# Priming and renumbering of the buffer-free semaphores in the MoE expert loop

A Trainium2 kernel in raw Bass, reviewed for correctness before it was run.

## The reference

~~~python
import math
import jax, jax.numpy as jnp
from jax import lax
import numpy as np
D_MODEL = 1024
BATCH = 1
SEQ = 256
DEPTH = 2
DEC_BATCH = 8
DEC_SEQ = 4
PAST_LEN = 2048
PAGE_SIZE = 128
N_A_LAYERS = (DEPTH + 1) // 2
N_C_LAYERS = DEPTH // 2
HA_HEADS = 4
HA_DK = 128
HA_DV = 128
HA_FDIM = HA_HEADS * HA_DK
HA_WIDTH = HA_HEADS * HA_DV
SC_WIDTH = D_MODEL - HA_WIDTH
SC_KERNEL = 3
EVEN_IN = 2 * HA_FDIM + 2 * HA_WIDTH + 3 * SC_WIDTH
EVEN_SPLITS = (HA_FDIM, 2 * HA_FDIM, 2 * HA_FDIM + HA_WIDTH, 2 * HA_FDIM + 2 * HA_WIDTH,
               2 * HA_FDIM + 2 * HA_WIDTH + SC_WIDTH, 2 * HA_FDIM + 2 * HA_WIDTH + 2 * SC_WIDTH)
GLA_HEADS = 4
GLA_KEY = D_MODEL // 2
GLA_VAL = D_MODEL
GLA_DK = GLA_KEY // GLA_HEADS
GLA_DV = GLA_VAL // GLA_HEADS
GLA_RANK = 16
GLA_NORMALIZER = 16.0
ODD_IN = 2 * GLA_KEY + 2 * GLA_VAL + GLA_RANK
ODD_SPLITS = (GLA_KEY, 2 * GLA_KEY, 2 * GLA_KEY + GLA_VAL, 2 * GLA_KEY + 2 * GLA_VAL)
MEM_LEN = 256
MEM_HEADS = 4
MEM_HD = D_MODEL // MEM_HEADS
N_GROUPS = 4
EXP_PER_GROUP = 8
TOP_K = 2
D_EXPERT = 512
CHUNK = 64
LN_EPS = 1e-5
RMS_EPS = 1e-6
DN_ALPHA = (2.0 * DEPTH) ** 0.25
DN_BETA = (8.0 * DEPTH) ** -0.25
kernel_name = "hgrn2_conv_gla_memxattn_hmoe_step"
def layer_norm(x, g, b):
    xf = x.astype(jnp.float32)
    mu = jnp.mean(xf, axis=-1, keepdims=True)
    var = jnp.mean(jnp.square(xf - mu), axis=-1, keepdims=True)
    y = (xf - mu) * lax.rsqrt(var + LN_EPS)
    return (y * g.astype(jnp.float32) + b.astype(jnp.float32)).astype(x.dtype)
def rms_norm_swish_gate(o, w, gate):
    of = o.astype(jnp.float32)
    y = of * lax.rsqrt(jnp.mean(of * of, axis=-1, keepdims=True) + RMS_EPS) * w.astype(jnp.float32)
    return (y * jax.nn.silu(gate.astype(jnp.float32))).astype(gate.dtype)
def gated_linear_recurrence(q, k, v, log_a, s0):
    f32 = jnp.float32
    bsz, T, H, _ = q.shape
    dv = v.shape[-1]
    c = min(CHUNK, T)
    n = -(-T // c)
    pad = n * c - T
    def to_chunks(t):
        t = jnp.pad(t.astype(f32), ((0, 0), (0, pad), (0, 0), (0, 0)))
        return t.reshape(bsz, n, c, H, t.shape[-1]).transpose(1, 0, 3, 2, 4)
    causal = jnp.tril(jnp.ones((c, c), dtype=bool))[:, :, None]
    def step(S, blk):
        qb, kb, vb, ab = blk
        b = jnp.cumsum(ab, axis=2)
        diff = b[:, :, :, None, :] - b[:, :, None, :, :]
        decay = jnp.exp(jnp.where(causal, diff, -jnp.inf))
        scores = jnp.einsum('bhtd,bhsd,bhtsd->bhts', qb, kb, decay)
        o = (jnp.einsum('bhts,bhsv->bhtv', scores, vb)
             + jnp.einsum('bhtd,bhdv->bhtv', qb * jnp.exp(b), S))
        b_last = b[:, :, -1:, :]
        S = (jnp.exp(b_last[:, :, 0, :])[..., None] * S
             + jnp.einsum('bhsd,bhsv->bhdv', kb * jnp.exp(b_last - b), vb))
        return S, o
    S, o = lax.scan(step, s0.astype(f32), (to_chunks(q), to_chunks(k), to_chunks(v), to_chunks(log_a)))
    o = o.transpose(1, 0, 3, 2, 4).reshape(bsz, n * c, H, dv)[:, :T]
    return o, S
def hgrn2_mix(q, f, i, g, lb, norm_w, s0):
    bsz, T, _ = q.shape
    z = f.astype(jnp.float32)
    log_f = jnp.logaddexp(jnp.log(lb), jnp.log1p(-lb) + jax.nn.log_sigmoid(z))
    k = (1.0 - lb) * jax.nn.sigmoid(-z)
    qa = jax.nn.silu(q.astype(jnp.float32))
    o, s = gated_linear_recurrence(qa.reshape(bsz, T, HA_HEADS, HA_DK),
                                   k.reshape(bsz, T, HA_HEADS, HA_DK),
                                   i.reshape(bsz, T, HA_HEADS, HA_DV),
                                   log_f.reshape(bsz, T, HA_HEADS, HA_DK), s0)
    o = rms_norm_swish_gate(o, norm_w, g.reshape(bsz, T, HA_HEADS, HA_DV))
    return o.reshape(bsz, T, HA_WIDTH), s
def short_conv_mix(b_gate, c_gate, h, w, buf):
    u = c_gate * h
    ext = jnp.concatenate([buf.astype(u.dtype), u], axis=1)
    T = u.shape[1]
    y = ext[:, 0:T] * w[:, 0]
    for j in range(1, SC_KERNEL):
        y = y + ext[:, j:j + T] * w[:, j]
    return b_gate * y, ext[:, T:]
def gla_mix(q, k, v, g, gz, w_gk2, b_gk2, norm_w, s0):
    bsz, T, _ = q.shape
    log_a = jax.nn.log_sigmoid((gz @ w_gk2 + b_gk2).astype(jnp.float32)) / GLA_NORMALIZER
    qs = q.astype(jnp.float32) * (GLA_DK ** -0.5)
    o, s = gated_linear_recurrence(qs.reshape(bsz, T, GLA_HEADS, GLA_DK),
                                   k.reshape(bsz, T, GLA_HEADS, GLA_DK),
                                   v.reshape(bsz, T, GLA_HEADS, GLA_DV),
                                   log_a.reshape(bsz, T, GLA_HEADS, GLA_DK), s0)
    o = rms_norm_swish_gate(o, norm_w, g.reshape(bsz, T, GLA_HEADS, GLA_DV))
    return o.reshape(bsz, T, GLA_VAL), s
def memory_attention(x, mem_k, mem_v, w_mq, w_mo):
    bsz, T, _ = x.shape
    q = (x @ w_mq).reshape(bsz, T, MEM_HEADS, MEM_HD)
    s = jnp.einsum('bthd,bmhd->bhtm', q, mem_k).astype(jnp.float32) * (MEM_HD ** -0.5)
    p = jax.nn.softmax(s, axis=-1).astype(mem_v.dtype)
    o = jnp.einsum('bhtm,bmhd->bthd', p, mem_v).reshape(bsz, T, MEM_HEADS * MEM_HD)
    return o @ w_mo
def hier_moe(x, w_grp, b_grp, w_er, b_er, w_gate, w_up, w_down):
    bsz, T, D = x.shape
    xt = x.reshape(bsz * T, D)
    grp_logits = (xt @ w_grp + b_grp).astype(jnp.float32)
    grp_prob = jax.nn.softmax(grp_logits, axis=-1)
    g_sel = jnp.argmax(grp_logits, axis=-1)
    g_w = jnp.take_along_axis(grp_prob, g_sel[:, None], axis=-1)
    e_logits = (jnp.einsum('nd,gde->nge', xt, w_er) + b_er).astype(jnp.float32)
    e_logits = jnp.take_along_axis(e_logits, g_sel[:, None, None], axis=1)[:, 0]
    top_v, top_i = lax.top_k(e_logits, TOP_K)
    top_w = jax.nn.softmax(top_v, axis=-1) * g_w
    e_w = jnp.sum(jax.nn.one_hot(top_i, EXP_PER_GROUP, dtype=jnp.float32) * top_w[..., None], axis=1)
    combine = (jax.nn.one_hot(g_sel, N_GROUPS, dtype=jnp.float32)[:, :, None]
               * e_w[:, None, :]).astype(x.dtype)
    out = jnp.zeros_like(xt)
    for gi in range(N_GROUPS):
        hid = (jax.nn.silu(jnp.einsum('nd,edf->nef', xt, w_gate[gi]))
               * jnp.einsum('nd,edf->nef', xt, w_up[gi]))
        out = out + jnp.einsum('nef,efd->nd', hid * combine[:, gi, :, None], w_down[gi])
    return out.reshape(bsz, T, D)
def trunk(x, s_hgrn, s_conv, s_gla, mem_k, mem_v,
          w_in_a, lb_a, conv_w, gnorm_a, w_out_a, w_in_c, w_gk2, b_gk2, gnorm_c, w_out_c,
          w_mq, w_mo, ln_g, ln_b, w_grp, b_grp, w_er, b_er, w_gate, w_up, w_down):
    lb = jnp.cumsum(jax.nn.softmax(lb_a.astype(jnp.float32), axis=0), axis=0)
    lb = lb - lb[0]
    new_hgrn, new_conv, new_gla = [], [], []
    for l in range(DEPTH):
        j = l // 2
        if l % 2 == 0:
            q, f, i, g, bg, cg, h = jnp.split(x @ w_in_a[j], EVEN_SPLITS, axis=-1)
            o_a, s_a = hgrn2_mix(q, f, i, g, lb[j], gnorm_a[j], s_hgrn[j])
            o_b, buf = short_conv_mix(bg, cg, h, conv_w[j], s_conv[j])
            mix = jnp.concatenate([o_a, o_b], axis=-1) @ w_out_a[j]
            new_hgrn.append(s_a)
            new_conv.append(buf)
        else:
            q, k, v, g, gz = jnp.split(x @ w_in_c[j], ODD_SPLITS, axis=-1)
            o_c, s_c = gla_mix(q, k, v, g, gz, w_gk2[j], b_gk2[j], gnorm_c[j], s_gla[j])
            mix = o_c @ w_out_c[j]
            new_gla.append(s_c)
        x = layer_norm(DN_ALPHA * x + mix, ln_g[l, 0], ln_b[l, 0])
        x = layer_norm(DN_ALPHA * x + memory_attention(x, mem_k[l], mem_v[l], w_mq[l], w_mo[l]),
                       ln_g[l, 1], ln_b[l, 1])
        x = layer_norm(DN_ALPHA * x + hier_moe(x, w_grp[l], b_grp[l], w_er[l], b_er[l],
                                               w_gate[l], w_up[l], w_down[l]),
                       ln_g[l, 2], ln_b[l, 2])
    return x, jnp.stack(new_hgrn), jnp.stack(new_conv), jnp.stack(new_gla)
def setup_inputs(seed: int = 0) -> dict:
    key = jax.random.key(seed)
    ks = iter(jax.random.split(key, 40))
    def nrm(shape, scale):
        return jax.random.normal(next(ks), shape, jnp.float32) * scale
    d_in = D_MODEL ** -0.5
    return {
        "x_prompt": nrm((BATCH, SEQ, D_MODEL), 1.0),
        "x_sample": nrm((DEC_BATCH, DEC_SEQ, D_MODEL), 1.0),
        "state_hgrn": nrm((N_A_LAYERS, DEC_BATCH, HA_HEADS, HA_DK, HA_DV), 0.5),
        "state_conv": nrm((N_A_LAYERS, DEC_BATCH, SC_KERNEL - 1, SC_WIDTH), 0.5),
        "state_gla": nrm((N_C_LAYERS, DEC_BATCH, GLA_HEADS, GLA_DK, GLA_DV), 0.3),
        "cache_mem_k": nrm((DEPTH, DEC_BATCH, MEM_LEN, MEM_HEADS, MEM_HD), 1.0),
        "cache_mem_v": nrm((DEPTH, DEC_BATCH, MEM_LEN, MEM_HEADS, MEM_HD), 1.0),
        "mem_prompt": nrm((BATCH, MEM_LEN, D_MODEL), 1.0),
        "w_in_a": nrm((N_A_LAYERS, D_MODEL, EVEN_IN), d_in),
        "lb_a": nrm((N_A_LAYERS, HA_FDIM), 0.5),
        "conv_w": nrm((N_A_LAYERS, SC_WIDTH, SC_KERNEL), SC_KERNEL ** -0.5),
        "gnorm_a": 1.0 + nrm((N_A_LAYERS, HA_DV), 0.02),
        "w_out_a": nrm((N_A_LAYERS, HA_WIDTH + SC_WIDTH, D_MODEL), (HA_WIDTH + SC_WIDTH) ** -0.5 * DN_BETA),
        "w_in_c": nrm((N_C_LAYERS, D_MODEL, ODD_IN), d_in),
        "w_gk2": nrm((N_C_LAYERS, GLA_RANK, GLA_KEY), GLA_RANK ** -0.5),
        "b_gk2": nrm((N_C_LAYERS, GLA_KEY), 0.1),
        "gnorm_c": 1.0 + nrm((N_C_LAYERS, GLA_DV), 0.02),
        "w_out_c": nrm((N_C_LAYERS, GLA_VAL, D_MODEL), GLA_VAL ** -0.5 * DN_BETA),
        "w_mq": nrm((DEPTH, D_MODEL, MEM_HEADS * MEM_HD), d_in),
        "w_mk": nrm((DEPTH, D_MODEL, MEM_HEADS * MEM_HD), d_in),
        "w_mv": nrm((DEPTH, D_MODEL, MEM_HEADS * MEM_HD), d_in),
        "w_mo": nrm((DEPTH, MEM_HEADS * MEM_HD, D_MODEL), (MEM_HEADS * MEM_HD) ** -0.5 * DN_BETA),
        "ln_g": 1.0 + nrm((DEPTH, 3, D_MODEL), 0.02),
        "ln_b": nrm((DEPTH, 3, D_MODEL), 0.02),
        "w_grp": nrm((DEPTH, D_MODEL, N_GROUPS), d_in),
        "b_grp": nrm((DEPTH, N_GROUPS), 0.01),
        "w_er": nrm((DEPTH, N_GROUPS, D_MODEL, EXP_PER_GROUP), d_in),
        "b_er": nrm((DEPTH, N_GROUPS, EXP_PER_GROUP), 0.01),
        "w_gate": nrm((DEPTH, N_GROUPS, EXP_PER_GROUP, D_MODEL, D_EXPERT), d_in),
        "w_up": nrm((DEPTH, N_GROUPS, EXP_PER_GROUP, D_MODEL, D_EXPERT), d_in),
        "w_down": nrm((DEPTH, N_GROUPS, EXP_PER_GROUP, D_EXPERT, D_MODEL), D_EXPERT ** -0.5 * DN_BETA),
    }
def reference(x_prompt, x_sample, state_hgrn, state_conv, state_gla, cache_mem_k, cache_mem_v, mem_prompt,
              w_in_a, lb_a, conv_w, gnorm_a, w_out_a, w_in_c, w_gk2, b_gk2, gnorm_c, w_out_c,
              w_mq, w_mk, w_mv, w_mo, ln_g, ln_b, w_grp, b_grp, w_er, b_er, w_gate, w_up, w_down):
    bsz = x_prompt.shape[0]
    mlen = mem_prompt.shape[1]
    mk_p = jnp.einsum('bmd,ldk->lbmk', mem_prompt, w_mk).reshape(DEPTH, bsz, mlen, MEM_HEADS, MEM_HD)
    mv_p = jnp.einsum('bmd,ldk->lbmk', mem_prompt, w_mv).reshape(DEPTH, bsz, mlen, MEM_HEADS, MEM_HD)
    z_hgrn = jnp.zeros((N_A_LAYERS, bsz, HA_HEADS, HA_DK, HA_DV), jnp.float32)
    z_conv = jnp.zeros((N_A_LAYERS, bsz, SC_KERNEL - 1, SC_WIDTH), x_prompt.dtype)
    z_gla = jnp.zeros((N_C_LAYERS, bsz, GLA_HEADS, GLA_DK, GLA_DV), jnp.float32)
    y_prompt, hgrn_p, conv_p, gla_p = trunk(
        x_prompt, z_hgrn, z_conv, z_gla, mk_p, mv_p,
        w_in_a, lb_a, conv_w, gnorm_a, w_out_a, w_in_c, w_gk2, b_gk2, gnorm_c, w_out_c,
        w_mq, w_mo, ln_g, ln_b, w_grp, b_grp, w_er, b_er, w_gate, w_up, w_down)
    y_sample, hgrn_s, conv_s, gla_s = trunk(
        x_sample, state_hgrn, state_conv, state_gla, cache_mem_k, cache_mem_v,
        w_in_a, lb_a, conv_w, gnorm_a, w_out_a, w_in_c, w_gk2, b_gk2, gnorm_c, w_out_c,
        w_mq, w_mo, ln_g, ln_b, w_grp, b_grp, w_er, b_er, w_gate, w_up, w_down)
    return (y_prompt, y_sample, hgrn_p, conv_p, gla_p, mk_p, mv_p, hgrn_s, conv_s, gla_s)
_drawn_inputs = setup_inputs
def setup_inputs(seed=0):
    import zlib
    import numpy as np
    out = dict(_drawn_inputs(seed))
    spreads = {}
    factors = {'gnorm_a': 4.667, 'gnorm_c': 21.471, 'b_grp': 8.0, 'b_er': 4.056}
    for name, (base, spread) in spreads.items():
        noise = np.random.default_rng([zlib.crc32(name.encode()), seed]).standard_normal(out[name].shape)
        drawn = base * np.exp(spread * noise) if base else spread * noise
        out[name] = __import__('jax').numpy.asarray(drawn.astype(out[name].dtype))
    for name, factor in factors.items():
        out[name] = (out[name] * factor).astype(out[name].dtype)
    return out
~~~

## The kernel before

This version passed the check below.

Parts that the change does not touch are left out, as marked.

~~~python
from contextlib import ExitStack
import concourse.bass as bass
from concourse import mybir
ALU = mybir.AluOpType
ACT = mybir.ActivationFunctionType
AX = mybir.AxisListType
F32 = mybir.dt.float32
I32 = mybir.dt.int32
P = 128
class Steps:
    def __init__(self, eng, own, base=0):
        self.eng, self.own, self.base, self.n, self.told = eng, own, base, 0, {}
    def step(self, ins):
        self.n += 1
        ins.then_inc(self.own, 1)
        self.eng.wait_ge(self.own, self.base + self.n)
    def tell(self, ins, sem, base=0):
        self.told[sem.name] = self.told.get(sem.name, 0) + 1
        ins.then_inc(sem, 1)
        self.eng.wait_ge(sem, base + self.told[sem.name])
def build(nc, I, O):
    _, SEQ, D = I["x_prompt"].shape
    DB, DS, _ = I["x_sample"].shape
    NA, _, HEADS, DK, HDV = I["state_hgrn"].shape
    NC_, GDV = I["state_gla"].shape[0], I["state_gla"].shape[4]
    DEPTH, _, MEM, MH, MHD = I["cache_mem_k"].shape
    GROUPS, EPG, _, DE = I["w_gate"].shape[1:]
    CW = I["conv_w"].shape[1]
    NE = GROUPS * EPG
    KC = D // P
    NS = DB * DS
    NT = SEQ + NS
    PT_ = SEQ // P
    ROWS = [P] * PT_ + [NS]
    TT = len(ROWS)
    HALF = 512
    SLOTS = 6
    CAP = 64
    PAIRS = NE // 2
    LEVELS = 8
    SL = 3
    MT_ = MEM // P
    RANK = I["w_gk2"].shape[1]
    ALPHA = (2.0 * DEPTH) ** 0.25
    LN_EPS, RMS_EPS = 1e-5, 1e-6
    assert NA == 1 and NC_ == 1 and DEPTH == 2 and PT_ == 2 and DK == P and DS == 4 and D == 1024
    DVC = [HDV // P, GDV // P]
# ... lines 48 to 50 left out
    with ctx:
        sems = {}
        def S(name):
            if name not in sems:
                sems[name] = ctx.enter_context(nc.semaphore(name))
            return sems[name]
        def sb(name, shape, dt=F32):
            return ctx.enter_context(nc.sbuf_tensor(name, shape, dt))
# ... lines 59 to 66 left out
        W = sb("W", [P, SLOTS, KC * HALF])
        X = sb("X", [P, TT, D])
        XT = sb("XT", [P, KC, NT])
        GB = sb("GB", [P, 2, D])
# ... lines 71 to 79 left out
        mv = sb("mv", [P, 4])
        small = sb("small", [P, 16, 4])
        rev = sb("rev", [P, EPG])
        rounds = sb("rounds", [1, 1], I32)
        SCR_WORDS = nc.sbuf_bytes_remaining // 4 - 8
        scr = sb("scr", [P, SCR_WORDS])
        ps = ctx.enter_context(nc.psum_tensor("ps", [P, 8, HALF], F32))
# ... lines 87 to 101 left out
        MIX = []
# ... lines 103 to 126 left out
        QT, KTP, VP = r.take(KC, NT), r.take(KC, MEM), r.take(MT_, D)
        KV = [r.take(MT_, D) for _ in range(3)]
        KT0 = r.take(KC, MEM)
        at = r.at
        PR = r.take(MH, MEM)
        PRT = r.take(MT_, MH * P)
        r.at = at
        KT = [KT0, r.take(KC, MEM)]
        SS, SST = r.take(MEM), r.take(MT_, P)
        OA = XT
        r = Region()
        LG, OHG, GE = r.take(TT, GROUPS + NE), r.take(TT, GROUPS), r.take(TT, GROUPS)
        SEL, OH1, OH2, WE8, AS8 = (r.take(TT, EPG) for _ in range(5))
        EM, THR = r.take(TT, GROUPS, EPG), r.take((NT - 1) // CAP)
        ASG, CMB, KEY, _ = r.take(TT, NE), r.take(TT, NE), r.take(TT, NE), None
        PG, PW, PWT = r.take(TT, 2, CAP), r.take(TT, 2, CAP), r.take(NT)
        XG, SG, H = r.take(KC, P), r.take(4, CAP), [r.take(4, CAP) for _ in range(2)]
        Y, ACC = r.take(D), r.take(TT, D)
# ... lines 145 to 147 left out
        F = HEADS * DK
# ... lines 149 to 163 left out
        UNIT = {u[:2]: n for n, u in enumerate(units) if u}
# ... lines 165 to 211 left out
        LNS = 3 * DEPTH
# ... lines 213 to 261 left out
        def _(pool):
# ... lines 263 to 270 left out
            for lv in range(1, LEVELS):
                B = 1 << lv
# ... lines 273 to 352 left out
        def _(pe):
# ... lines 354 to 538 left out
                        for c in range(2):
                            at = (2 * h + c) * NS + b * DS
                            for i2 in range(MT_):
                                last = mm(ps[:, 5, at:at + DS], KV[i % 3][:, i2, (2 * h + c) * P:(2 * h + c + 1) * P],
                                          SST[:, i2, (b * MH + h) * DS:(b * MH + h + 1) * DS], start=(i2 == 0), stop=(i2 == MT_ - 1))
                    last.then_inc(S("pv_done"), 1)
                for t in range(PT_):
                    pe.wait_ge(S("pr_ready"), count_at("pr_ready", l, t + 1))
                    for i in range(MT_):
                        for h in range(MH):
                            last = tr(ps[:, 6 + i, h * P:(h + 1) * P], PR[:, h, i * P:(i + 1) * P], ident[:])
                    last.then_inc(S("prt_ps"), 1)
                    pe.wait_ge(S("prt_sb"), count_at("prt_sb", l, t + 1))
                    for k in range(KC):
                        for i in range(MT_):
                            last = mm(ps[:, 2 * t + k // 4, (k % 4) * P:(k % 4 + 1) * P], VP[:, i, k * P:(k + 1) * P],
                                      PRT[:, i, (k // 2) * P:(k // 2 + 1) * P], start=(i == 0), stop=(i == MT_ - 1))
                    last.then_inc(S("po_ps"), 1)
                pe.wait_ge(S("oa_ready"), count_at("oa_ready", l, 3))
            def moe(l):
                pe.wait_ge(S("router_in"), 16 * (GROUPS + 3) * (l + 1))
                for t in range(TT):
                    for k in range(KC):
                        last = mm(ps[0:ROWS[t], 0, t * 64:t * 64 + GROUPS + NE], XT[:, k, cols(t)], router_w[:, k, :],
                                  start=(k == 0), stop=(k == KC - 1))
                last.then_inc(S("logits"), 1)
                pe.wait_ge(S("assigned"), count_at("assigned", l, 1))
                for t in range(TT):
                    for u in range(t + 1):
                        last = mm(ps[:, 1, t * NE:(t + 1) * NE], upper[:] if u == t else ones[:], ASG[:, u, :],
                                  start=(u == 0), stop=(u == t))
                for u in range(TT):
                    last = mm(ps[:, 1, TT * NE:(TT + 1) * NE], ones[:], ASG[:, u, :], start=(u == 0), stop=(u == TT - 1))
                last.then_inc(S("ranks"), 1)
                pe.wait_ge(S("rounds_known"), count_at("rounds_known", l, 1))
                rm1 = pe.value_load(rounds[0:1, 0:1], min_val=0, max_val=4)
                def scatter(it):
                    for n in range(2 * TT):
                        t, j = n // 2, n % 2
                        if n >= 2:
                            pe.wait_ge(S(f"acc{l}"), it * (2 * TT) + (n - 1))
                        last = mm(ps[0:ROWS[t], 7 - n % 2, :], PWT[:, cols(t)], Y[:, j * HALF:(j + 1) * HALF], start=True, stop=True)
                        last.then_inc(S(f"scat{l}"), 1)
                with pe.Fori(0, rm1 + 1) as rd:
                    with pe.Fori(0, PAIRS) as p:
                        it = rd * PAIRS + p
                        pe.wait_ge(S(f"pg_part{l}"), it * TT + TT)
                        for k in range(KC):
                            for t in range(TT):
                                last = mm(ps[:, k // 4, (k % 4) * P:(k % 4 + 1) * P], X[0:ROWS[t], t, k * P:(k + 1) * P],
                                          PG[0:ROWS[t], t, :, :].rearrange("p j c -> p (j c)"), start=(t == 0), stop=(t == TT - 1))
                            if k == 3:
                                last.then_inc(S(f"xg_ps0{l}"), 1)
                        last.then_inc(S(f"xg_ps1{l}"), 1)
                        pe.wait_ge(S(f"y_sb{l}"), it + 1)
                        pe.wait_ge(S(f"pwt_sb{l}"), it + 1)
                        scatter(it)
                        pe.wait_ge(S(f"acc{l}"), it * (2 * TT) + 2 * TT)
                        pe.wait_ge(S(f"pw_part{l}"), it * TT + TT)
                        for t in range(TT):
                            last = tr(ps[:, 6, cols(t)], PW[0:ROWS[t], t, :, :].rearrange("p j c -> p (j c)"), ident[0:ROWS[t], 0:ROWS[t]])
                        last.then_inc(S(f"pwt_ps{l}"), 1)
                        pe.wait_ge(S(f"xg_a{l}"), it + 1)
                        pe.wait_ge(S(f"xg_d{l}"), it + 1)
                        for j in range(2):
                            for n, name in enumerate(("gate", "up")):
                                s = 2 * j + n
                                pe.wait_ge(S((f"sg{l}", f"h_ready{l}")[n]), it * 2 + j)
                                pe.wait_ge(S(f"e_in{l}_{s}"), 16 * (it + 1))
                                w = W[:, s, :].rearrange("p (k n) -> p k n", k=KC)
                                for f in range(DE // P):
                                    for k in range(KC):
                                        last = mm(ps[:, 2 + n, f * CAP:(f + 1) * CAP], w[:, k, f * P:(f + 1) * P],
                                                  XG[:, k, j * CAP:(j + 1) * CAP], start=(k == 0), stop=(k == KC - 1))
                                last.then_inc(S(f"{name}_done{l}"), 1)
                        for j in range(2):
                            pe.wait_ge(S(f"e_in{l}_{4 + j}"), 16 * (it + 1))
                            pe.wait_ge(S(f"h_ready{l}"), it * 2 + j + 1)
                            w = W[:, 4 + j, :].rearrange("p (k n) -> p k n", k=DE // P)
                            for n in range(2):
                                for f in range(DE // P):
                                    last = mm(ps[j * CAP:(j + 1) * CAP, 4 + n, :], H[j][:, f, :], w[:, f, n * HALF:(n + 1) * HALF],
                                              start=(f == 0), stop=(f == DE // P - 1))
                            last.then_inc(S(f"down_done{l}"), 1)
                pe.wait_ge(S(f"y_sb{l}"), rm1 * PAIRS + (PAIRS + 1))
                pe.wait_ge(S(f"pwt_sb{l}"), rm1 * PAIRS + (PAIRS + 1))
                scatter(rm1 * PAIRS + PAIRS)
                pe.wait_ge(S(f"acc{l}"), rm1 * (PAIRS * 2 * TT) + (PAIRS + 1) * 2 * TT)
            pe.wait_ge(S("consts"), 1)
            mm(ps[:, 0, 0:P], ones[:], upper[:], start=True, stop=True).then_inc(S("iota_ps"), 1)
            run_jobs(("xt", 0))
            for l in range(DEPTH):
                run_jobs(("in", l))
                mixer(l)
                project_out(l, MIX[l]["o"], "out", 1 + 3 * l)
                run_jobs(("mem", l))
                attention(l)
                project_out(l, OA, "mo", 2 + 3 * l)
                run_jobs(("xt", 2 + 3 * l))
                moe(l)
                if l + 1 < DEPTH:
                    run_jobs(("xt", 3 + 3 * l))
        @block.scalar
        def _(act):
            st = Steps(act, S("act_step"))
            fn = act.activation
            def load_gb(inst):
                l, n = (inst - 1) // 3, (inst - 1) % 3
                if inst > 1:
                    act.wait_ge(S("ln_done"), 3 * (inst - 1))
                act.dma_start(GB[:, 0, :], I["ln_g"][l, n].partition_broadcast(P)).then_inc(S("gb_in"), 16)
                act.dma_start(GB[:, 1, :], I["ln_b"][l, n].partition_broadcast(P)).then_inc(S("gb_in"), 16)
            def empty_jobs(stage, before=None):
                for n, (kind, name, c) in jobs[stage]:
                    act.wait_ge(S("pipe_full"), n + 1)
                    bank = ps[:, 6 + n % 2, :]
                    l = stage[1]
                    m = MIX[l] if l < 2 else None
                    full = bank[:, 0:NT]
                    if kind == "xt":
                        src = bank.rearrange("p (k t) -> p k t", k=4)[:, :, 0:ROWS[name]]
                        ins = fn(XT[:, 4 * c:4 * c + 4, cols(name)], src, ACT.Copy)
                    elif kind == "feat" and name[:2] == "mq":
                        ins = fn(QT[:, 4 * int(name[2]) + c, :], full, ACT.Copy, scale=float(MHD) ** -0.5)
                    elif kind == "feat" and name in ("bg", "cg", "h"):
                        ins = fn(m["conv"][("bg", "cg", "h").index(name)][:, c, :], full, ACT.Copy)
                    elif kind == "feat" and name == "f":
                        ins = fn(m["b"][:, c, :], full, ACT.Copy)
                    elif kind == "feat" and name == "q" and l == 0:
                        ins = fn(m["q"][:, c, :], full, ACT.Silu)
                    elif kind == "feat" and name == "q":
                        ins = fn(m["q"][:, c, :], full, ACT.Copy, scale=float(DK) ** -0.5)
                    elif kind == "feat" and name == "k":
                        ins = fn(m["k"][:, c, :], full, ACT.Copy)
                    elif kind == "feat":
                        ins = fn(m["g"][:, 4 * (name == "g1") + c, :], full, ACT.Silu)
                    elif kind == "gz":
                        ins = fn(gz[:], bank[0:RANK, 0:NT], ACT.Copy)
                    elif kind == "gk":
                        ins = fn(m["b"][:, c, :], full, ACT.Identity, bias=bgk2[:, c:c + 1])
                    elif kind == "tok":
                        at = HALF * (name == "v1")
                        ins = fn(m["v"][0:ROWS[c], c, at:at + HALF], bank[0:ROWS[c], :], ACT.Copy)
                    elif kind == "mt":
                        memT = KV[1].rearrange("p i d -> p (i d)").rearrange("p (k m) -> p k m", k=KC)
# ... lines 684 to 703 left out
                    st.step(fn(m["qd"], m["b"][:, h, :], ACT.Exp))
                    st.step(fn(m["dec"], m["dec"], ACT.Exp))
                    st.tell(fn(m["kd"], m["kd"], ACT.Exp), S("ex_ready"))
                    act.wait_ge(S("ktok_ps"), count_at("ktok_ps", l, h + 1))
                    st.step(fn(m["ktok"][:, 0:PT_, :], ps[:, 5, 0:PT_ * P].rearrange("p (t c) -> p t c", t=PT_), ACT.Copy))
                    st.tell(fn(m["ktok"][0:NS, PT_, :], ps[0:NS, 5, PT_ * P:(PT_ + 1) * P], ACT.Copy), S("ktok"))
                    act.wait_ge(S("s_ps"), count_at("s_ps", l, h + 1))
                    st.tell(fn(m["s1"], ps[:, 7, 0:dvc * P], ACT.Copy), S("s1_ready"))
                    act.wait_ge(S("o_ps"), count_at("o_ps", l, h + 1))
                    for c in range(dvc):
                        ins = fn(m["sq"][:, c, :], ps[:, 5 + c, 0:NT], ACT.Square)
                        if c < dvc - 1:
                            st.step(ins)
                    st.tell(ins, S("sq_ready"))
                    act.wait_ge(S("ms_ready"), count_at("ms_ready", l, h + 1))
                    st.tell(fn(m["rs"], m["rs"], ACT.Sqrt), S("root"))
            def norm(inst):
                for t in range(TT):
                    act.wait_ge(S("var_ready"), 3 * (inst - 1) + t + 1)
                    st.tell(fn(mv[0:ROWS[t], 2:3], mv[0:ROWS[t], 2:3], ACT.Sqrt), S("std_ready"))
            def attention(l):
                def keys(n, dst):
                    for j in range(2):
                        act.wait_ge(S("kt_full"), count_at("kt_full", l, 4 * n + j + 1))
                        st.tell(fn(dst[:, 2 * j:2 * j + 2, :].rearrange("p c m -> p (c m)"), ps[:, j, :], ACT.Copy), S("kt_a"))
                keys(0, KTP)
                empty_jobs(("xt", 1 + 3 * l))
                load_gb(2 + 3 * l)
                empty_jobs(("mq", l))
                for b in range(DB):
                    if b >= 2:
                        act.wait_ge(S("ssc"), count_at("ssc", l, b - 1))
                    keys(b + 1, KT[b % 2])
                act.wait_ge(S("ssc"), count_at("ssc", l, DB))
                st.tell(fn(SST.rearrange("p i c -> p (i c)"), ps[:, 4, 0:MEM], ACT.Copy), S("ss_sb"))
                act.wait_ge(S("smax"), count_at("smax", l, 1))
                st.tell(fn(SS, ps[:, 5, 0:MEM], ACT.Exp, bias=small[:, 0, 0:1], accum_out=small[:, 1, 0:1]), S("sexp"))
                act.wait_ge(S("spt_ps"), count_at("spt_ps", l, 1))
                st.tell(fn(SST.rearrange("p i c -> p (i c)"), ps[:, 4, 0:MEM], ACT.Copy), S("spt_sb"))
                for t in range(PT_):
                    act.wait_ge(S("pmax"), count_at("pmax", l, t + 1))
                    for h in range(MH):
                        ins = fn(PR[:, h, :], ps[:, 2 * t + h // 2, (h % 2) * MEM:(h % 2 + 1) * MEM], ACT.Exp,
                                 bias=small[:, 2, h:h + 1], accum_out=small[:, 3, h:h + 1])
                        if h < MH - 1:
                            st.step(ins)
                    st.tell(ins, S("pexp"))
                    act.wait_ge(S("prt_ps"), count_at("prt_ps", l, t + 1))
                    st.step(fn(PRT[:, 0, :], ps[:, 6, :], ACT.Copy))
                    st.tell(fn(PRT[:, 1, :], ps[:, 7, :], ACT.Copy), S("prt_sb"))
                    if t == 0:
                        act.wait_ge(S("pv_done"), count_at("pv_done", l, DB))
                        st.tell(fn(OA[:, :, SEQ:NT], ps[:, 5, 0:KC * NS].rearrange("p (k t) -> p k t", k=KC), ACT.Copy), S("oa_ready"))
                    act.wait_ge(S("po_ps"), count_at("po_ps", l, t + 1))
                    st.step(fn(OA[:, 0:4, cols(t)], ps[:, 2 * t, :].rearrange("p (k t) -> p k t", k=4), ACT.Copy))
                    st.tell(fn(OA[:, 4:8, cols(t)], ps[:, 2 * t + 1, :].rearrange("p (k t) -> p k t", k=4), ACT.Copy), S("oa_ready"))
            def moe(l):
                act.wait_ge(S("gdiff"), count_at("gdiff", l, 1))
                st.step(fn(GE, GE, ACT.Exp))
                st.tell(fn(small[:, 6, 0:TT], small[:, 6, 0:TT], ACT.Exp), S("gexp"))
                act.wait_ge(S("rounds_known"), count_at("rounds_known", l, 1))
                rm1 = act.value_load(rounds[0:1, 0:1], min_val=0, max_val=4)
                with act.Fori(0, rm1 + 1) as rd:
                    with act.Fori(0, PAIRS) as p:
                        it = rd * PAIRS + p
                        act.wait_ge(S(f"xg_ps0{l}"), it + 1)
                        fn(XG[:, 0:4, :].rearrange("p k c -> p (k c)"), ps[:, 0, :], ACT.Copy).then_inc(S(f"xg_a{l}"), 1)
                        act.wait_ge(S(f"pwt_ps{l}"), it + 1)
                        fn(PWT, ps[:, 6, 0:NT], ACT.Copy).then_inc(S(f"pwt_sb{l}"), 1)
                        for j in range(2):
                            act.wait_ge(S(f"gate_done{l}"), it * 2 + (j + 1))
                            act.wait_ge(S(f"h_ready{l}"), it * 2 + j)
                            fn(SG.rearrange("p f c -> p (f c)"), ps[:, 2, 0:4 * CAP], ACT.Silu).then_inc(S(f"sg{l}"), 1)
                        act.wait_ge(S(f"down_done{l}"), it * 2 + 2)
                        fn(Y, ps[:, 4:6, :].rearrange("p j n -> p (j n)"), ACT.Copy).then_inc(S(f"y_sb{l}"), 1)
            load_gb(1)
            empty_jobs(("xt", 0))
            for l in range(DEPTH):
                empty_jobs(("in", l))
                mixer(l)
                norm(1 + 3 * l)
                empty_jobs(("mem", l))
                attention(l)
                norm(2 + 3 * l)
                empty_jobs(("xt", 2 + 3 * l))
                load_gb(3 + 3 * l)
                moe(l)
                norm(3 + 3 * l)
                if l + 1 < DEPTH:
                    empty_jobs(("xt", 3 + 3 * l))
                    load_gb(4 + 3 * l)
        @block.vector
        def _(dve):
            st = Steps(dve, S("dve_step"))
            step, tell = st.step, st.tell
            tt, ts, stt, cp, red = (dve.tensor_tensor, dve.tensor_scalar, dve.scalar_tensor_tensor,
                                    dve.tensor_copy, dve.tensor_reduce)
            def bc(ap, *shape):
                return ap.to_broadcast(list(shape))
            def conv(m):
                bg, cg, hh = m["conv"]
                up, us, C = m["up"], m["us"], CW // P
                dve.wait_ge(S("pipe_free"), number(("in", 0), "h"))
                step(dve.memset(up[:, :, 0:2], 0.0))
                dve.wait_ge(S("conv_ps"), 1)
                for c in range(C):
                    step(tt(up[:, c, 2:], cg[:, c, 0:SEQ], hh[:, c, 0:SEQ], ALU.mult))
                    step(tt(us[:, c, :, 2:], cg[:, c, SEQ:].rearrange("p (b t) -> p b t", b=DB),
                            hh[:, c, SEQ:].rearrange("p (b t) -> p b t", b=DB), ALU.mult))
                    step(cp(us[:, c, :, 0:2], ps[:, 0, c * 16:(c + 1) * 16].rearrange("p (b j) -> p b j", b=DB)))
                step(cp(conv_tail[:, :, 0:2], up[:, :, SEQ:SEQ + 2]))
                for c in range(C - 1):
                    step(cp(conv_tail[:, c, 2:].rearrange("p (b j) -> p b j", b=DB), us[:, c, :, DS:DS + 2]))
                tell(cp(conv_tail[:, C - 1, 2:].rearrange("p (b j) -> p b j", b=DB), us[:, C - 1, :, DS:DS + 2]), S("conv_u"))
                dve.wait_ge(S("small_in"), 16 * 6)
                for c in range(C):
                    for y, u, gate in ((m["o"][:, HEADS + c, 0:SEQ], lambda j: up[:, c, j:j + SEQ], bg[:, c, 0:SEQ]),
                                       (m["o"][:, HEADS + c, SEQ:].rearrange("p (b t) -> p b t", b=DB), lambda j: us[:, c, :, j:j + DS],
                                        bg[:, c, SEQ:].rearrange("p (b t) -> p b t", b=DB))):
                        step(ts(y, u(0), convw[:, c, 0:1], None, ALU.mult))
                        step(stt(y, u(1), convw[:, c, 1:2], y, ALU.mult, ALU.add))
                        step(stt(y, u(2), convw[:, c, 2:3], y, ALU.mult, ALU.add))
                        step(tt(y, y, gate, ALU.mult))
                dve.wait_ge(S("conv_ps"), 2)
                tell(cp(conv_tok, ps[0:2 + 2 * DB, 1, :]), S("conv_out"))
            def halves(x, lv, upto):
                v = x[:, 0:upto].rearrange("p (n two h) -> p n two h", two=2, h=(1 << lv) // 2)
                return v[:, :, 0, :], v[:, :, 1, :]
            def mixer(l):
                m, dvc = MIX[l], DVC[l]
                nv = dvc * P
                dv = nv
                if l == 0:
                    conv(m)
                z = m["b"]
                dve.wait_ge(S("pipe_free"), number(("in", l)))
                dve.wait_ge(S("softplus"), count_at("softplus", l, 1))
                zf, tf = (x.rearrange("p h t -> p (h t)") for x in (z, m["tmp"]))
                if l == 0:
# ... lines 843 to 852 left out
                for h in range(HEADS):
# ... lines 854 to 881 left out
                    for t in range(TT):
                        R, L, C = ROWS[t], (LEVELS if t < PT_ else SL), ROWS[t]
# ... lines 884 to 919 left out
            def norm(inst, src=None):
                dve.wait_ge(S("gb_in"), 32 * inst)
                i = 2 * ((inst - 1) // 3) + ((inst - 1) % 3)
                for t in range(TT):
                    R = ROWS[t]
# ... lines 925 to 943 left out
            def attention(l):
# ... lines 945 to 949 left out
                for b in range(DB):
                    if b >= 2:
                        dve.wait_ge(S("ssc"), count_at("ssc", l, b - 1))
                    keys(b + 1, KT[b % 2])
                dve.wait_ge(S("ss_rows"), count_at("ss_rows", l, 1))
                step(red(small[:, 0, 1:2], ps[:, 5, 0:MEM], AX.X, ALU.max))
                tell(ts(small[:, 0, 0:1], small[:, 0, 1:2], -1.0, None, ALU.mult), S("smax"))
                dve.wait_ge(S("sexp"), count_at("sexp", l, 1))
                step(dve.reciprocal(small[:, 1, 1:2], small[:, 1, 0:1]))
                tell(ts(SS, SS, small[:, 1, 1:2], None, ALU.mult), S("sp_ready"))
                for t in range(PT_):
                    dve.wait_ge(S("psc"), count_at("psc", l, t + 1))
                    step(red(small[:, 4, 0:MH], ps[:, 2 * t:2 * t + 2, :].rearrange("p a (b m) -> p (a b) m", m=MEM), AX.X, ALU.max))
                    tell(ts(small[:, 2, 0:MH], small[:, 4, 0:MH], -1.0, None, ALU.mult), S("pmax"))
                    dve.wait_ge(S("pexp"), count_at("pexp", l, t + 1))
                    step(dve.reciprocal(small[:, 5, 0:MH], small[:, 3, 0:MH]))
                    tell(tt(PR, PR, bc(small[:, 5, 0:MH].unsqueeze(2), P, MH, MEM), ALU.mult), S("pr_ready"))
            def one_hot(dst, src, mx, n):
                step(red(mx, src, AX.X, ALU.max))
                step(tt(dst, src, bc(mx.unsqueeze(2), P, TT, n), ALU.is_equal))
                step(tt(dst, dst, bc(rev[:, 0:n].unsqueeze(1), P, TT, n), ALU.mult))
                step(red(small[:, 15, 0:TT], dst, AX.X, ALU.max))
                step(tt(dst, dst, bc(small[:, 15, 0:TT].unsqueeze(2), P, TT, n), ALU.is_equal))
            def moe(l):
                gm, m1, m2, dif, gw, w1, w2 = (small[:, n, 0:TT] for n in (4, 5, 7, 6, 8, 9, 10))
                dve.wait_ge(S("memv_out"), 16 * (l + 1))
                dve.wait_ge(S("router_in"), 16 * (GROUPS + 3) * (l + 1))
                step(dve.memset(LG, 0.0))
                dve.wait_ge(S("logits"), count_at("logits", l, 1))
                for t in range(TT):
                    R = ROWS[t]
                    step(tt(LG[0:R, t, :], ps[0:R, 0, t * 64:t * 64 + GROUPS + NE], router_b[0:R, :], ALU.add))
                one_hot(OHG, LG[:, :, 0:GROUPS], gm, GROUPS)
                step(tt(GE, LG[:, :, 0:GROUPS], bc(gm.unsqueeze(2), P, TT, GROUPS), ALU.subtract))
                for t in range(TT):
                    step(tt(EM[:, t, :, :], LG[:, t, GROUPS:].rearrange("p (g e) -> p g e", g=GROUPS),
                            bc(OHG[:, t, :].unsqueeze(2), P, GROUPS, EPG), ALU.mult))
                    step(red(SEL[:, t, :], EM[:, t, :, :].rearrange("p g e -> p e g"), AX.X, ALU.add))
                one_hot(OH1, SEL, m1, EPG)
                flat = [x.rearrange("p t e -> p (t e)") for x in (SEL, OH1)]
                step(stt(flat[0], flat[1], -3.0e38, flat[0], ALU.mult, ALU.add))
                one_hot(OH2, SEL, m2, EPG)
                tell(tt(dif, m2, m1, ALU.subtract), S("gdiff"))
                dve.wait_ge(S("gexp"), count_at("gexp", l, 1))
                step(red(gw, GE, AX.X, ALU.add))
                step(ts(w1, dif, 1.0, None, ALU.add))
                step(tt(w1, w1, gw, ALU.mult))
                step(dve.reciprocal(w1, w1))
                step(tt(w2, w1, dif, ALU.mult))
                step(tt(AS8, OH1, OH2, ALU.add))
                step(tt(OH1, OH1, bc(w1.unsqueeze(2), P, TT, EPG), ALU.mult))
                step(tt(OH2, OH2, bc(w2.unsqueeze(2), P, TT, EPG), ALU.mult))
                step(tt(WE8, OH1, OH2, ALU.add))
                step(tt(OHG, OHG, bc(valid[:].unsqueeze(2), P, TT, GROUPS), ALU.mult))
                for t in range(TT):
                    og = bc(OHG[:, t, :].unsqueeze(2), P, GROUPS, EPG)
                    for dst, src in ((ASG, AS8), (CMB, WE8)):
                        step(tt(dst[:, t, :].rearrange("p (g e) -> p g e", g=GROUPS), og, bc(src[:, t:t + 1, :], P, GROUPS, EPG), ALU.mult))
                step(dve.memset(ACC, 0.0))
                tell(dve.memset(small[:, 15, :], 0.0), S("assigned"))
                dve.wait_ge(S("ranks"), count_at("ranks", l, 1))
                step(red(small[:, 11, 0:1], ps[:, 1, TT * NE:(TT + 1) * NE], AX.X, ALU.max))
                step(ts(THR, iota[:, 1:1 + (NT - 1) // CAP], float(CAP), small[:, 11, 0:1], ALU.mult, ALU.is_lt))
                step(red(small[:, 12, 0:1], THR, AX.X, ALU.add))
                asg, key = ASG.rearrange("p t e -> p (t e)"), KEY.rearrange("p t e -> p (t e)")
                step(stt(key, ps[:, 1, 0:TT * NE], 1.0, asg, ALU.add, ALU.mult))
                step(ts(key, key, -1.0, None, ALU.add))
                tell(dve.memset(PWT, 0.0), S(f"pwt_sb{l}"))
                tell(dve.memset(Y, 0.0), S(f"y_sb{l}"))
                tell(cp(rounds[:], small[0:1, 12, 0:1]), S("rounds_known"))
                rm1 = dve.value_load(rounds[0:1, 0:1], min_val=0, max_val=4)
                io = bc(iota[:, 0:CAP].unsqueeze(1), P, 2, CAP)
                with dve.Fori(0, rm1 + 1) as rd:
                    with dve.Fori(0, PAIRS) as p:
                        it = rd * PAIRS + p
                        dve.wait_ge(S(f"xg_ps1{l}"), it)
                        dve.wait_ge(S(f"pwt_ps{l}"), it)
                        for t in range(TT):
                            k2 = KEY[:, t, bass.ds(p * 2, 2)].unsqueeze(2)
                            tt(PG[:, t, :, :], io, bc(k2, P, 2, CAP), ALU.is_equal).then_inc(S(f"pg_part{l}"), 1)
                        dve.wait_ge(S(f"pg_part{l}"), it * TT + TT)
                        for t in range(TT):
                            w2e = CMB[:, t, bass.ds(p * 2, 2)].unsqueeze(2)
                            tt(PW[:, t, :, :], PG[:, t, :, :], bc(w2e, P, 2, CAP), ALU.mult).then_inc(S(f"pw_part{l}"), 1)
                        dve.wait_ge(S(f"xg_ps1{l}"), it + 1)
                        cp(XG[:, 4:8, :].rearrange("p k c -> p (k c)"), ps[:, 1, :]).then_inc(S(f"xg_d{l}"), 1)
                        for n in range(2 * TT):
                            t, j = n // 2, n % 2
                            dve.wait_ge(S(f"scat{l}"), it * (2 * TT) + (n + 1))
                            a = ACC[0:ROWS[t], t, j * HALF:(j + 1) * HALF]
                            tt(a, a, ps[0:ROWS[t], 7 - n % 2, :], ALU.add).then_inc(S(f"acc{l}"), 1)
                        for j in range(2):
                            dve.wait_ge(S(f"sg{l}"), it * 2 + (j + 1))
                            dve.wait_ge(S(f"up_done{l}"), it * 2 + (j + 1))
                            tt(H[j].rearrange("p f c -> p (f c)"), SG.rearrange("p f c -> p (f c)"), ps[:, 3, 0:4 * CAP],
                               ALU.mult).then_inc(S(f"h_ready{l}"), 1)
                    ts(key, key, -float(CAP), None, ALU.add).then_inc(S(f"round_end{l}"), 1)
                    dve.wait_ge(S(f"round_end{l}"), rd + 1)
                for n in range(2 * TT):
                    t, j = n // 2, n % 2
                    dve.wait_ge(S(f"scat{l}"), rm1 * (PAIRS * 2 * TT) + (PAIRS * 2 * TT + n + 1))
                    a = ACC[0:ROWS[t], t, j * HALF:(j + 1) * HALF]
                    tt(a, a, ps[0:ROWS[t], 7 - n % 2, :], ALU.add).then_inc(S(f"acc{l}"), 1)
                dve.wait_ge(S(f"acc{l}"), rm1 * (PAIRS * 2 * TT) + (PAIRS + 1) * 2 * TT)
            dve.wait_ge(S("iota_ps"), 1)
            step(cp(iota[:], ps[:, 0, 0:P]))
            tell(ts(rev[:], iota[:, 0:EPG], -1.0, float(EPG), ALU.mult, ALU.add), S("iota_ready"))
            for l in range(DEPTH):
                mixer(l)
                norm(1 + 3 * l)
                attention(l)
                norm(2 + 3 * l)
                moe(l)
                norm(3 + 3 * l, ACC)
_INS = ["x_prompt", "x_sample", "state_hgrn", "state_conv", "state_gla", "cache_mem_k", "cache_mem_v", "mem_prompt",
        "w_in_a", "lb_a", "conv_w", "gnorm_a", "w_out_a", "w_in_c", "w_gk2", "b_gk2", "gnorm_c", "w_out_c",
        "w_mq", "w_mk", "w_mv", "w_mo", "ln_g", "ln_b", "w_grp", "b_grp", "w_er", "b_er", "w_gate", "w_up", "w_down"]
def kernel(**inputs):
    import numpy as _np
    import concourse.bacc as _bacc
    from concourse.bass_utils import run_bass_kernel_spmd as _run
    nc = _bacc.Bacc("TRN2", target_bir_lowering=False, num_devices=1)
    arrays, I, O = {}, {}, {}
    for name in _INS:
        a = _np.ascontiguousarray(inputs[name])
        arrays[f"in_{name}"] = a
        I[name] = nc.dram_tensor(f"in_{name}", a.shape, mybir.dt.from_np(a.dtype), kind="ExternalInput").ap()
    like = {k: inputs[k].shape for k in _INS}
    depth, _, mem, mh, mhd = like["cache_mem_k"]
    outs = [
        ("y_prompt", like["x_prompt"]), ("y_sample", like["x_sample"]),
        ("hgrn_p", (like["state_hgrn"][0], 1) + tuple(like["state_hgrn"][2:])),
        ("conv_p", (like["state_conv"][0], 1) + tuple(like["state_conv"][2:])),
        ("gla_p", (like["state_gla"][0], 1) + tuple(like["state_gla"][2:])),
        ("mem_k", (depth, 1, mem, mh, mhd)), ("mem_v", (depth, 1, mem, mh, mhd)),
        ("hgrn_s", like["state_hgrn"]), ("conv_s", like["state_conv"]), ("gla_s", like["state_gla"]),
    ]
    for name, shape in outs:
        O[name] = nc.dram_tensor(f"out_{name}", tuple(shape), F32, kind="ExternalOutput").ap()
    build(nc, I, O)
    r = _run(nc, [arrays], core_ids=[0])
    return tuple(r.results[0][f"out_{name}"] for name, _ in outs)
~~~

## The change

In the expert loop, four semaphores (`xg_ps1`, `pwt_ps`, `sg`, `h_ready`) tell a producer that a buffer is free again, and their first wait used to ask for zero. The change has the vector engine give each of them one increment before the loop, as `pwt_sb` and `y_sb` already receive, so that the first trip waits for a real "free" signal. Every wait on these four counts is raised by one to match. The order of the work and the arithmetic stay as they were.

~~~diff
--- before.py
+++ after.py
@@ -602,9 +602,9 @@
                         pe.wait_ge(S(f"xg_d{l}"), it + 1)
                         for j in range(2):
                             for n, name in enumerate(("gate", "up")):
                                 s = 2 * j + n
-                                pe.wait_ge(S((f"sg{l}", f"h_ready{l}")[n]), it * 2 + j)
+                                pe.wait_ge(S((f"sg{l}", f"h_ready{l}")[n]), it * 2 + (j + 1))
                                 pe.wait_ge(S(f"e_in{l}_{s}"), 16 * (it + 1))
                                 w = W[:, s, :].rearrange("p (k n) -> p k n", k=KC)
                                 for f in range(DE // P):
                                     for k in range(KC):
@@ -612,9 +612,9 @@
                                                   XG[:, k, j * CAP:(j + 1) * CAP], start=(k == 0), stop=(k == KC - 1))
                                 last.then_inc(S(f"{name}_done{l}"), 1)
                         for j in range(2):
                             pe.wait_ge(S(f"e_in{l}_{4 + j}"), 16 * (it + 1))
-                            pe.wait_ge(S(f"h_ready{l}"), it * 2 + j + 1)
+                            pe.wait_ge(S(f"h_ready{l}"), it * 2 + (j + 2))
                             w = W[:, 4 + j, :].rearrange("p (k n) -> p k n", k=DE // P)
                             for n in range(2):
                                 for f in range(DE // P):
                                     last = mm(ps[j * CAP:(j + 1) * CAP, 4 + n, :], H[j][:, f, :], w[:, f, n * HALF:(n + 1) * HALF],
@@ -767,13 +767,13 @@
                     with act.Fori(0, PAIRS) as p:
                         it = rd * PAIRS + p
                         act.wait_ge(S(f"xg_ps0{l}"), it + 1)
                         fn(XG[:, 0:4, :].rearrange("p k c -> p (k c)"), ps[:, 0, :], ACT.Copy).then_inc(S(f"xg_a{l}"), 1)
-                        act.wait_ge(S(f"pwt_ps{l}"), it + 1)
+                        act.wait_ge(S(f"pwt_ps{l}"), it + 2)
                         fn(PWT, ps[:, 6, 0:NT], ACT.Copy).then_inc(S(f"pwt_sb{l}"), 1)
                         for j in range(2):
                             act.wait_ge(S(f"gate_done{l}"), it * 2 + (j + 1))
-                            act.wait_ge(S(f"h_ready{l}"), it * 2 + j)
+                            act.wait_ge(S(f"h_ready{l}"), it * 2 + (j + 1))
                             fn(SG.rearrange("p f c -> p (f c)"), ps[:, 2, 0:4 * CAP], ACT.Silu).then_inc(S(f"sg{l}"), 1)
                         act.wait_ge(S(f"down_done{l}"), it * 2 + 2)
                         fn(Y, ps[:, 4:6, :].rearrange("p j n -> p (j n)"), ACT.Copy).then_inc(S(f"y_sb{l}"), 1)
             load_gb(1)
@@ -1013,34 +1013,36 @@
                 step(red(small[:, 12, 0:1], THR, AX.X, ALU.add))
                 asg, key = ASG.rearrange("p t e -> p (t e)"), KEY.rearrange("p t e -> p (t e)")
                 step(stt(key, ps[:, 1, 0:TT * NE], 1.0, asg, ALU.add, ALU.mult))
                 step(ts(key, key, -1.0, None, ALU.add))
+                for n, free in enumerate(("xg_ps1", "pwt_ps", "sg", "h_ready")):
+                    tell(dve.memset(small[:, 13, n:n + 1], 0.0), S(f"{free}{l}"))
                 tell(dve.memset(PWT, 0.0), S(f"pwt_sb{l}"))
                 tell(dve.memset(Y, 0.0), S(f"y_sb{l}"))
                 tell(cp(rounds[:], small[0:1, 12, 0:1]), S("rounds_known"))
                 rm1 = dve.value_load(rounds[0:1, 0:1], min_val=0, max_val=4)
                 io = bc(iota[:, 0:CAP].unsqueeze(1), P, 2, CAP)
                 with dve.Fori(0, rm1 + 1) as rd:
                     with dve.Fori(0, PAIRS) as p:
                         it = rd * PAIRS + p
-                        dve.wait_ge(S(f"xg_ps1{l}"), it)
-                        dve.wait_ge(S(f"pwt_ps{l}"), it)
+                        dve.wait_ge(S(f"xg_ps1{l}"), it + 1)
+                        dve.wait_ge(S(f"pwt_ps{l}"), it + 1)
                         for t in range(TT):
                             k2 = KEY[:, t, bass.ds(p * 2, 2)].unsqueeze(2)
                             tt(PG[:, t, :, :], io, bc(k2, P, 2, CAP), ALU.is_equal).then_inc(S(f"pg_part{l}"), 1)
                         dve.wait_ge(S(f"pg_part{l}"), it * TT + TT)
                         for t in range(TT):
                             w2e = CMB[:, t, bass.ds(p * 2, 2)].unsqueeze(2)
                             tt(PW[:, t, :, :], PG[:, t, :, :], bc(w2e, P, 2, CAP), ALU.mult).then_inc(S(f"pw_part{l}"), 1)
-                        dve.wait_ge(S(f"xg_ps1{l}"), it + 1)
+                        dve.wait_ge(S(f"xg_ps1{l}"), it + 2)
                         cp(XG[:, 4:8, :].rearrange("p k c -> p (k c)"), ps[:, 1, :]).then_inc(S(f"xg_d{l}"), 1)
                         for n in range(2 * TT):
                             t, j = n // 2, n % 2
                             dve.wait_ge(S(f"scat{l}"), it * (2 * TT) + (n + 1))
                             a = ACC[0:ROWS[t], t, j * HALF:(j + 1) * HALF]
                             tt(a, a, ps[0:ROWS[t], 7 - n % 2, :], ALU.add).then_inc(S(f"acc{l}"), 1)
                         for j in range(2):
-                            dve.wait_ge(S(f"sg{l}"), it * 2 + (j + 1))
+                            dve.wait_ge(S(f"sg{l}"), it * 2 + (j + 2))
                             dve.wait_ge(S(f"up_done{l}"), it * 2 + (j + 1))
                             tt(H[j].rearrange("p f c -> p (f c)"), SG.rearrange("p f c -> p (f c)"), ps[:, 3, 0:4 * CAP],
                                ALU.mult).then_inc(S(f"h_ready{l}"), 1)
                     ts(key, key, -float(CAP), None, ALU.add).then_inc(S(f"round_end{l}"), 1)
~~~

## The check

The check is the build for the chip, then a run in the instruction-level simulator with its race detector on. The run must end, and the outputs must be finite and agree with the reference within bounds. The ways it can end:

A. it passes
B. a data race: two accesses to the same memory (SBUF, PSUM or DRAM) that nothing orders, a PSUM bank conflict among them
C. a semaphore race: a wait that different increments can meet, or an increment or clear that is not ordered with a wait and can change what the wait sees
D. deadlock or hang: instructions wait on each other for ever, whether the build finds the cycle, the simulator stops, or the run times out
E. NaN or inf turns up in an output or on the way
F. wrong values: finite, but they differ from the reference by more than the check allows
G. a read of memory that was never written or still holds another tile's data, or an access out of bounds
H. the build refuses the kernel: no space, an operand or instruction that the hardware rules do not allow, or a check of the builder such as low-precision accumulation
I. the chip stops the program with an error

## The review, before the run

**Completeness of the renumbering.** This is the first risk, since one missed wait becomes one event too weak.
- `xg_ps1`: PE increments once per trip. DVE waits `it + 1` before rewriting PG and `it + 2` before copying bank 1.
- `pwt_ps`: PE increments once per trip. DVE waits `it + 1` before rewriting PG and PW. ACT waits `it + 2` before reading bank 6.
- `sg`: ACT increments twice per trip. PE waits `it * 2 + (j + 1)` before refilling the gate bank. DVE waits `it * 2 + (j + 2)` before reading SG.
- `h_ready`: DVE increments twice per trip. PE waits `+ (j + 1)` before the up matmuls and `+ (j + 2)` before down. ACT waits `+ (j + 1)` before overwriting SG.

That is eight wait statements in the shown code, and all are raised by exactly one. `xg_ps0`, `xg_a`, `xg_d`, `gate_done`, `up_done`, `down_done`, `acc`, `scat`, `pg_part` and `pw_part` are not primed and not shifted.

**Names.** `f"{free}{l}"` gives `xg_ps10`, `pwt_ps0`, `sg0`, `h_ready0` for l = 0, the same strings the loop uses. `xg_ps0{l}` gives `xg_ps00` and `xg_ps01`, so nothing collides. The names carry the layer, so layer 1 starts from zero and is primed again. `told` is 1 for each.

**First trip, it = 0.** After priming all four stand at 1.
- DVE passes `xg_ps1 >= 1` and `pwt_ps >= 1`, then writes PG.
- PE raises `xg_ps1` to 2 and DVE's copy at `it + 2` proceeds.
- The transpose raises `pwt_ps` to 2 and ACT's PWT copy proceeds.
- Gate j = 0 passes `sg >= 1`, and up j = 0 passes `h_ready >= 1`.
- ACT passes `h_ready >= 1`, writes SG, and `sg` becomes 2.
- DVE passes `sg >= 2`, writes H[0], and `h_ready` becomes 2.
- Gate j = 1 needs `sg >= 2`, and up j = 1 needs `h_ready >= 2`.
- Down 0 needs 2 and down 1 needs 3.

At it = 1 the counts are `xg_ps1` = `pwt_ps` = 2 and `sg` = `h_ready` = 3. The waits ask for 2 and 3. The offset stays at one across the `rd` loop because `it = rd * PAIRS + p` is continuous.

**Two engines incrementing one semaphore.** `sg` is now incremented by DVE and ACT, and `xg_ps1` and `pwt_ps` by DVE and PE. Each priming `tell` waits for its own completion before `rounds_known` is sent. PE and ACT wait for `rounds_known` before entering the loop. No PE or ACT increment can therefore stand in for the priming one. The earlier version already does this with `pwt_sb` and `y_sb`.

**Buffers and banks.**
- SG is overwritten only after the previous product is counted in `h_ready`.
- Bank 2 is refilled only after the Silu, and bank 3 only after the multiply.
- PG is rewritten after `xg_ps1` of the previous trip, and PW after `pwt_ps`.
- Bank 6 is shared by scatter and transpose. It is still held by `acc` on the PE side and by `pwt_sb` before the next scatter.
- H[j] is rewritten only after `up_done` of the next trip, which PE issues after the earlier down matmuls.

Each ordering equals the previous one in real events.

**Deadlock.** The primes depend only on DVE's own small memsets, so no new cycle appears.

**Memory and shapes.** `small` is `[P, 16, 4]`, and `small[:, 13, n:n+1]` for n = 0..3 is in range. No shown code uses row 13. The MoE uses rows 4 to 12 and 15. These are plain fp32 SBUF writes.

**Limits.** At most 5 rounds of 16 pairs give 80 trips, so `h_ready` reaches 161, below `scat` at 486. The new wait values are simple register expressions like those already present. No semaphore is added.

**Numerics.** Nothing changes. KEY, PWT and Y are untouched by the primes.

**Least trust.** The omitted sync and pool code deserves it. A wait there on one of the four names would now be one too weak, as would a live value kept in row 13. Weight slots are naturally released by `gate_done`, `up_done` and `down_done`, which did not move.

Chances: A 94%, B 2%, C 1.5%, D 1%, E 0.2%, F 0.7%, G 0.2%, H 0.3%, I 0.1%.

Forecast: A.

## The result

The version passed the check.

## Which parts matter

Each of these was run through the same check:

- the change without its part at lines 771 to 775 (from `act.wait_ge(S(f"pwt_ps{l}"), it + 1)`) of the kernel before: failed with a data race ("RaceCondition: Single-core race (core 0) / READ(scr) without proper synchronization with prior op WRITE(scr) which is Activation instruction #163, but this READ is only synchronized with Activation instructions through #161. / Prior Instruction I-4349 : ACT Activation wait:S[pwt_ps0]>=R[Activation_tmp_4344] out=[dt.float32@scr_set+1408:[[17967, 128], [1, 288]]] in=[dt.float32@ps_set+3072:[[4096, 128], [1, 288]], 0, 1, 0] func=ActivationFunctionType.Copy  update:S[pwt_sb0]++1")
- the change without its part at lines 1025 to 1026 (from `dve.wait_ge(S(f"xg_ps1{l}"), it)`) of the kernel before: passed the check
- the change without its part at lines 1034 to 1042 (from `dve.wait_ge(S(f"xg_ps1{l}"), it + 1)`) of the kernel before: failed with a data race ("PsumBankConflict: PSUM bank conflict (core 0): PE WRITE(ps) and the earlier DVE READ(ps) both use PSUM bank 1, partitions 0-31, and nothing orders them: the earlier instruction is DVE instruction #400 and engine PE is only synchronized with DVE instructions through #396. Two engines may not access one 2048-byte PSUM bank within the same 32-partition quadrant at the same time, reads included and whether or not their bytes overlap (here partitions 0-127 on DVE and 0-127 on PE): the bank is one single-ported RAM per partition and the hardware does not arbit")

## Why

The four free semaphores gain one increment each before the loop, and all eight waits on them rise by one. After `it` full trips, `xg_ps1` and `pwt_ps` stand at `it + 1` and `sg` and `h_ready` at `it * 2 + 1`. Each raised wait therefore asks for the same real event as before. Two runs with a part left out show waits where the extra one is needed, and a third shows a pair where it is not.

**PWT copy on ACT.** In one trip PE runs `scatter(it)`, which reads PWT, then the transposes that raise `pwt_ps`. The wait `act.wait_ge(S(f"pwt_ps{l}"), it + 2)` asks for this trip's transposes, so it also places the copy after the scatter reads. With `it + 1` left in place, the priming increment stands in for those transposes. That run failed with a race between a READ of `scr` and an ACT copy that waits on `pwt_ps0` and writes 288 columns, which is NT and so PWT. The message does not name the reader; the scatter matmul is the only shown reader of PWT. It is synchronised only through #161 and the copy is #163, which fits the XG copy standing between them. The left-out part also holds ACT's `h_ready` wait, whose need this run does not show by itself.

**Bank 1 copy on DVE.** `dve.wait_ge(S(f"xg_ps1{l}"), it + 2)` asks for this trip's gather. With `it + 1` the copy may start before the gather matmuls write the bank. That run failed with a bank 1 conflict: DVE instruction #400 reads, and PE is ordered only through #396. The distance fits the code. PE waits for the last PG write through `pg_part`; three PW writes follow, then the copy. The `sg` wait in the same part is not isolated by this run.

**Start of the DVE trip.** The version with `xg_ps1` at `it` and `pwt_ps` at `it` passed, so these two waits need no raise. The code shows why.
- In the trip before, DVE already waited for that trip's gather ahead of its bank 1 copy, so PE is done with PG.
- It also waited for `up_done`, and PE issues the transposes before those matmuls. The Trainium skill's page "TensorE: Matmul & The Clock Gate" says matmuls complete in program order, so PW is free too.

**The primes.** Each `tell` waits for its own increment, and the primes come before `rounds_known`. PE and ACT wait for `rounds_known` before their loops, so no loop increment can be mixed with a prime. Names carry the layer, so layer 1 starts from zero.

**Slips not run.**
- Raised waits without the primes would stop at the first trip. DVE's `xg_ps1` wait stands before its PG writes, and PE's `pg_part` wait stands before the gather that raises `xg_ps1`. DVE would wait for PE's gather, and PE for DVE's PG.
- A down wait left at `it * 2 + j + 1` would be met at j = 1 by the prime and H[0] on the first trip, and PE could read H[1] before DVE wrote it. At j = 0 it would do no harm, since PE's raised up wait at j = 1 already asks for H[0].
- A gate wait left at `it * 2 + j` would let the second gate group refill bank 2 before the first Silu had read it.

The runs do not settle whether each of the PE waits, the `h_ready` wait on ACT or the `sg` wait on DVE is needed on its own, nor what the first failure would be without the primes.

## On a chip

No chip run is shown. The Trainium skill's page "PSUM — Partial Sum Buffer" says that engines meeting in one bank and quadrant raise an error and can corrupt data, so the bank orderings checked here matter there as well. Whether a hardware semaphore holds counts such as 486 on `scat`, or the 1280 that the `e_in` waits ask for after 80 trips, rests on nothing shown, though those counts are the same as before the change.

## The review in hindsight

The forecast was right. The deciding step was listing every shown wait on the four names, eight in all, and checking that each rose by one while the offset stayed constant across `it = rd * PAIRS + p`. The check that `rounds_known` keeps PE and ACT behind the primes closed the question of two engines incrementing one semaphore.

One omission is small, and what the review said there is true. The review opens with "one missed wait becomes one event too weak" and later credits PG's safety to "`xg_ps1` of the previous trip" and PW's to `pwt_ps`, without asking whether another wait already gives that order. The run with the two trip-start waits left unraised passed. DVE's own bank 1 wait and its `up_done` waits in the trip before already cover both buffers.

## What to carry to other kernels

When a semaphore gains a priming increment, list every wait on it on every engine and shift each by the same amount. A wait for "data ready" left behind is met one event early, and two runs here turned into a race that way; another wait on the same engine may still cover it. A wait for "buffer free" left behind may be harmless if a later wait in the previous trip already implies it, so follow the full chain before calling it needed. Place the primes, each waited for, before the signal that releases the other engines into the loop, so that no loop increment can stand in for a prime.
